# Two-layer trunk with mLSTM, differential attention, MLPs and RMS norms

A Trainium2 kernel in raw Bass, and a series of changes to it. Each change is traced through the code, then its result is given.

The kernel runs a residual trunk of 1024 channels by 1024 tokens: an mLSTM mixer and an MLP, then differential attention and an MLP, with norms between. Weight panels are loaded by DMA, split by Pool into high and low parts, multiplied by TensorE into the halves of `dps`, and evacuated by VectorE, which counts each half in `evac`. In attention, each head's query, key and value sit in `a_next`; ScalarE and VectorE split the query and key into `q_hi`, `q_lo` and `k_st`, and DMAs copy the query parts to the other 64 partitions. TensorE writes scores to `aps`, VectorE takes maxima and combines the two softmaxes, ScalarE exponentiates, and dense work for later panels is fed between the steps. Counting semaphores order all engines, and dependent VectorE instructions use the self-waiting `Chain`.

## The inputs

The reference program's inputs, by name, type and shape:

~~~text
x: float32 [1, 1024, 1024]
ln_mix: float32 [2, 1024]
ln_mlp: float32 [2, 1024]
w_up: float32 [2, 1024, 4096]
w_down: float32 [2, 4096, 1024]
ln_f: float32 [1024]
mlstm_w_in: float32 [1, 1024, 3080]
mlstm_b_gate: float32 [1, 8]
mlstm_norm: float32 [1, 1024]
mlstm_w_out: float32 [1, 1024, 1024]
diff_w_in: float32 [1, 1024, 3072]
diff_lam: float32 [1, 4, 64]
diff_norm: float32 [1, 128]
diff_w_out: float32 [1, 1024, 1024]
ssd_w_in: float32 [0, 1024, 6176]
ssd_conv_w: float32 [0, 4, 4096]
ssd_conv_b: float32 [0, 4096]
ssd_dt_bias: float32 [0, 32]
ssd_A_log: float32 [0, 32]
ssd_D: float32 [0, 32]
ssd_norm: float32 [0, 2048]
ssd_w_out: float32 [0, 2048, 1024]
~~~

## The kernel

This version passes the check below. Parts that the changes do not touch are left out, as marked.

~~~python
import math
import concourse.bass as bass
from concourse import mybir
from contextlib import ExitStack
import numpy as np
D = 1024
S = 1024
P = 128
NT = D // P
HALF = S // 2
NB = S // P
DFF = 4 * D
MH = 4
MV = D // MH
MQ = MV // 2
AH = 8
EPS = 1e-6
CAP = 15.0
NEG = -1e30
BATCHES = [-(-(m + 1) // 3) for m in range(NB)]
BEFORE = [sum(BATCHES[:m]) for m in range(NB)]
BATCH = sum(BATCHES)
RSQRT_LINKS = 9
FEED_AT = [(4, 0, 0), (2, 3, 2), (2, 2, 2), (1, 2, 2), (1, 2, 2), (0, 2, 1), (1, 2, 1), (1, 2, 1),
           (1, 4, 2)]
FEED = 3 * 16
assert sum(map(sum, FEED_AT[:NB])) < 40
SWAP_AT = [1, 3]
MAP = [slice(0, 64), slice(64, 128)]
LAM_INIT = 0.8 - 0.6 * math.exp(-0.3 * 1)
def rope_constants():
    dh = D // (2 * AH)
    inv = (np.float32(10000.0) ** (-np.arange(0, dh, 2, dtype=np.float32) / np.float32(dh))).astype(np.float32)
    ang = np.arange(S, dtype=np.float32)[None, :] * inv[:, None]
    c, s = np.cos(ang), np.sin(ang)
    return (np.concatenate([c, c, c, c], 0).astype(np.float32),
            np.concatenate([-s, s, -s, s], 0).astype(np.float32))
class Chain:
    def __init__(self, engine, sem):
        self.engine, self.sem, self.base, self.n = engine, sem, 0, 0
    def link(self, ins):
        ins.then_inc(self.sem, 1)
        self.n += 1
        self.engine.wait_ge(self.sem, self.base + self.n)
    def turn(self, start, index, per):
        self.base, self.n = start + index * per, 0
    def straight(self, start):
        self.base, self.n = start, 0
class Feed:
    def __init__(self, do, total):
        self.do, self.total, self.at = do, total, 0
    def __call__(self, n):
        end = min(self.at + n, self.total)
        self.do(self.at, end)
        self.at = end
def trunk(nc, x, ln_mix, ln_mlp, w_up, w_down, ln_f, m_w_in, m_b, m_norm, m_w_out,
          a_w_in, a_lam, a_norm, a_w_out, cos_t, sin_t, out):
    f32, f32r, i32 = mybir.dt.float32, mybir.dt.float32r, mybir.dt.int32
    ALU, ACT, AX = mybir.AluOpType, mybir.ActivationFunctionType, mybir.AxisListType
    ds = bass.ds
    G_GATE = 0
    G_MIX = [1, 1 + 24 + 8 + 64]
    G_OUT = [g + 24 for g in G_MIX]
    G_MLP = [g + 8 for g in G_OUT]
    LATE = [MV // P, 1]
    EARLY = [NT - n for n in LATE]
    HID_OUT = [0, 2 * LATE[0] + 64]
    HID_MLP = [n + 2 * late for n, late in zip(HID_OUT, LATE)]
    hspill = nc.dram_tensor("hspill", [P, NT, S], f32, kind="Internal").ap()
    with ExitStack() as ctx:
        def sem(name):
            return ctx.enter_context(nc.semaphore(name))
        def sb(name, shape, dt=f32, stack=ctx):
            return stack.enter_context(nc.sbuf_tensor(name, shape, dt))
        h = sb("h", [P, NT, S])
        rstd_bc = sb("rstd_bc", [P, 2, HALF])
        acc = sb("acc", [P, 2, HALF])
        relu = sb("relu", [P, 2, HALF])
        sq = sb("sq", [P, 2, HALF])
        ident = sb("ident", [P, P])
        ones = sb("ones", [P, P])
        mask_sl = sb("mask_sl", [P, P])
        mask_qk = sb("mask_qk", [P, P])
        gains = sb("gains", [P, 6 * NT + 1])
        again = sb("again", [P, 1])
        gbias = sb("gbias", [36, 2])
        small = sb("small", [P, 12, NB])
        rstd = sb("rstd", [P, NB])
        cols = sb("cols", [P, 3, NB, MH])
# ... lines 90 to 111 left out
        with ExitStack() as s:
# ... lines 113 to 119 left out
            cb = sb("cb", [P, 8, P], stack=s)
        two = (sb("two_hi", [P, NT, S], f32r), sb("two_lo", [P, NT, S], f32r))
        MIX_IN = [one, two]
        MLP_IN, MLP_HID = [two, one], [one, two]
        NORM_TO = [one, two, two, one]
        def flat(t):
            return t.rearrange("p a b -> p (a b)")
        sc, rowsel, rows = sq, relu, flat(acc[:, :, :])
        mv_cur, mk_cur, mq_cur = m_cur[:, 0:2], m_cur[:, 2], m_cur[:, 3]
        kw, em, pm, qs = (cb[:, 2 * j:2 * j + 2] for j in range(4))
        selrow = flat(cb[:, :, :])
        hnf = flat(hn[:, :, :])
        g_z = flat(rowsel[:, :, :])
        g_ti, g_tf, g_ex = (flat(sc[q:q + MH]) for q in (0, 32, 64))
        g_nlf, g_afloor, g_akey, g_astate = (flat(nm[q:q + MH]) for q in (0, 32, 64, 96))
        g_li, g_nb = hnf[0:MH, 0:S], hnf[0:MH, S:2 * S]
        g_m = m_cur[0:MH, 0]
        g_out = m_cur[:, 1]
        gain = gains[:, 0:5 * NT].rearrange("p (e t) -> p e t", t=NT)
        ROW = [0, 2, 1, 3, 4]
# ... lines 140 to 143 left out
        dps = ctx.enter_context(nc.psum_tensor("dps", [P, 2, HALF], f32))
        aps = ctx.enter_context(nc.psum_tensor("aps", [P, 4, HALF], f32))
        mps = ctx.enter_context(nc.psum_tensor("mps", [P, 2, HALF], f32))
# ... lines 147 to 188 left out
        def _(sp):
            def load_panel(g, slot, src):
                if g is not None:
                    sp.wait_ge(w_split, g - 2)
                sp.dma_start(w_raw[:, slot], src).then_inc(w_ld[slot], 16)
            def tiles(w, col):
                return w[:, ds(col, P)].rearrange("(t p) n -> p t n", p=P)
            x_v = x[0].rearrange("(n p) d -> p n d", p=P)
            def load_x(start, end):
                for d in range(start, end):
                    sp.dma_start(x_tok[:, :, d * P:(d + 1) * P],
                                 x_v[:, :, d * P:(d + 1) * P]).then_inc(x_ld[d], 16)
# ... lines 201 to 213 left out
            def mixer_loads(layer):
                def six(i, first=False):
                    g = G_MIX[layer] + 6 * i
                    for p in range(6):
# ... lines 218 to 275 left out
            sp.wait_ge(out_st, 16 * NB)
        @block.gpsimd
        def _(pool):
            nc.gpsimd.memset(w_raw[:, 0], 0.0).then_inc(const_ok, 1)
            nc.gpsimd.memset(ident[:, :], 0.0).then_inc(pool_chain, 1)
            nc.gpsimd.memset(mask_sl[:, :], 0.0).then_inc(pool_chain, 1)
            nc.gpsimd.memset(mask_qk[:, :], 0.0).then_inc(pool_chain, 1)
            nc.gpsimd.memset(ones[:, :], 1.0).then_inc(pool_chain, 1)
            pool.wait_ge(pool_chain, 4)
            nc.gpsimd.affine_select(out=ident[:, :], in_=ident[:, :], compare_op=ALU.not_equal,
                                    fill=1.0, base=0, pattern=[[-1, P]],
                                    channel_multiplier=1).then_inc(const_ok, 1)
            nc.gpsimd.affine_select(out=mask_sl[:, :], in_=mask_sl[:, :], compare_op=ALU.is_ge,
                                    fill=NEG, base=0, pattern=[[1, P]],
                                    channel_multiplier=-1).then_inc(const_ok, 1)
            nc.gpsimd.affine_select(out=mask_qk[:, :], in_=mask_qk[:, :], compare_op=ALU.is_ge,
                                    fill=NEG, base=0, pattern=[[-1, P]],
                                    channel_multiplier=1).then_inc(const_ok, 1)
            def split(g, slot, use, first=False):
                pool.wait_ge(w_ld[slot], 16 * use)
                if not first:
                    pool.wait_ge(half_done, 2 * (g - 1))
                nc.gpsimd.tensor_tensor(w_hi[:, slot], w_raw[:, slot],
                                        ones[:, :].unsqueeze(1).broadcast_to([P, NT, P]),
                                        ALU.mult).then_inc(pool_chain, 1)
                pool.wait_ge(pool_chain, 4 + g)
                nc.gpsimd.tensor_tensor(w_lo[:, slot], w_raw[:, slot], w_hi[:, slot].bitcast(f32),
                                        ALU.subtract).then_inc(w_split, 1)
            split(1, 1, 1, first=True)
            for n in range(2, 2 * NT):
                pool.wait_ge(emit_hi, n + 1)
                if n >= 4:
                    pool.wait_ge(x_added, n - 3)
                nc.gpsimd.tensor_tensor(acc[:, n % 2], acc[:, n % 2], sq[:, n % 2], ALU.add).then_inc(x_added, 1)
            split(2, 0, 1)
            def pairs(start, end):
                with pool.Fori(0, (end - start) // 2) as i:
                    split(start + 2 * i, 1, i + (start + 1) // 2)
                    split(start + 1 + 2 * i, 0, i + (start + 1) // 2)
# ... lines 315 to 328 left out
            def rotate(hd, j):
                x, partner = a_next[:, j], swap[:, j]
                pool.wait_ge(swapped[j], 64 * hd + 64)
                nc.gpsimd.tensor_tensor(partner, partner, sinb[:, :], ALU.mult).then_inc(pool_rot, 1)
                nc.gpsimd.tensor_tensor(x, x, cosb[:, :], ALU.mult).then_inc(pool_rot, 1)
                pool.wait_ge(pool_rot, 4 * hd + 2 * j + 2)
                nc.gpsimd.tensor_tensor(x, x, partner, ALU.add).then_inc(rot_ready, 1)
            def attention_head(i, a, more=True):
                g = 3 * (a + 1) + G_MIX[1]
                for p in range(3):
                    if p < 2:
                        rotate(2 * i + a, p)
                    if more:
                        split(g + p + 6 * i, (g + p) % 2, (g + p + 1) // 2 + 3 * i)
# ... lines 343 to 360 left out
        def _(pe):
            def half_panel(g, slot, half, hi, lo, ready=None, base=0, hook=None):
                if half == 0:
                    pe.wait_ge(w_split, g)
# ... lines 365 to 375 left out
                last.then_inc(half_done, 1)
            def dense(x_in, g0, slot0, start, end):
                for u in range(start, end):
                    p, half, k = u // 16, (u // 8) % 2, u % 8
                    g, slot = g0 + p, (slot0 + p) % 2
                    if k == 0:
                        if half == 0:
                            pe.wait_ge(w_split, g)
                        pe.wait_ge(evac, 2 * g + half - 1)
                    rh, rl = (t[:, k, half * HALF:(half + 1) * HALF] for t in x_in)
                    nc.tensor.matmul(dps[:, half], w_hi[:, slot, k], rh, start=(k == 0), stop=False)
                    nc.tensor.matmul(dps[:, half], w_lo[:, slot, k], rh, start=False, stop=False)
                    last = nc.tensor.matmul(dps[:, half], w_hi[:, slot, k], rl, start=False, stop=(k == NT - 1))
                    if k == NT - 1:
                        last.then_inc(half_done, 1)
# ... lines 391 to 398 left out
            def broadcast_rstd(e):
                pe.wait_ge(rstd_ready, e + 1)
                for j in range(NB):
                    last = nc.tensor.matmul(aps[:, j // 4, (j % 4) * P:(j % 4 + 1) * P],
                                            rstd[:, j:j + 1].broadcast_to([P, P]), ident[:, :],
                                            start=True, stop=True)
                last.then_inc(bc_done, 1)
            def first_panel(g, e):
                half_panel(g, g % 2, 0, *NORM_TO[e], act_ready, 16 * e)
                sum_squares(e)
                half_panel(g, g % 2, 1, *NORM_TO[e], act_ready, 16 * e,
                           hook=lambda: broadcast_rstd(e))
            def panels(g, slot0, n, hi, lo, ready=None, base=0, skip=0):
                for p in range(skip, n):
                    for half in range(2):
                        half_panel(g + p, (slot0 + p) % 2, half, hi, lo,
                                   ready if p == 0 else None, base)
            def mlp(layer):
                g0, e = G_MLP[layer], 2 * layer + 1
                s0 = g0 % 2
                A, H = MLP_IN[layer], MLP_HID[layer]
# ... lines 420 to 423 left out
                def down(c):
                    g = g0 + 16 * c + 8
                    panels(g, s0, 2, *H, ready=hid_ready, base=HID_MLP[layer] + 16 * c)
                    with pe.Fori(1, 4) as i:
                        panels(g + 2 * i, s0, 2, *H)
# ... lines 429 to 433 left out
            def out_tile(layer, half, k):
                g, slot, (hi, lo) = G_OUT[layer], G_OUT[layer] % 2, MIX_IN[layer]
                rh, rl = hi[:, k, half * HALF:(half + 1) * HALF], lo[:, k, half * HALF:(half + 1) * HALF]
                nc.tensor.matmul(dps[:, half], w_hi[:, slot, k], rh, start=(k == 0), stop=False)
                nc.tensor.matmul(dps[:, half], w_lo[:, slot, k], rh, start=False, stop=False)
                return nc.tensor.matmul(dps[:, half], w_hi[:, slot, k], rl, start=False, stop=(k == NT - 1))
            def early_tile(layer, k):
                if 0 <= k < EARLY[layer]:
                    if k == 0:
                        pe.wait_ge(w_split, G_OUT[layer])
                        pe.wait_ge(evac, 2 * G_OUT[layer])
                    pe.wait_ge(y_early, EARLY[0] * layer + k + 1)
                    for half in range(2):
                        out_tile(layer, half, k)
            def out_product(layer):
                g = G_OUT[layer]
                for half in range(2):
                    for k in range(EARLY[layer], NT):
                        pe.wait_ge(hid_ready, HID_OUT[layer] + LATE[layer] * half + k - EARLY[layer] + 1)
                        last = out_tile(layer, half, k)
                    last.then_inc(half_done, 1)
                panels(g, g % 2, 2, *MIX_IN[layer], skip=1)
                with pe.Fori(1, 4) as i:
                    panels(g + 2 * i, g % 2, 2, *MIX_IN[layer])
            pe.wait_ge(const_ok, 4)
            for s in range(NT + 2):
# ... lines 460 to 468 left out
                if s == 0:
                    pe.wait_ge(gain_ld, 16 * 5)
                    n_rows = 6 * NT + 1
                    nc.tensor.transpose(mps[:, 1, 0:n_rows], gain_rows,
                                        ident[0:n_rows, 0:n_rows]).then_inc(gain_done, 1)
                if s >= 2:
                    d = s - 2
# ... lines 476 to 489 left out
            def gate_transposes():
                pe.wait_ge(gate_act, 2)
                for c in range(NB):
                    last = nc.tensor.transpose(aps[:, c // 4, (c % 4) * P:(c % 4 + 1) * P],
                                               g_out[:, c * P:(c + 1) * P], ident[:, :])
                last.then_inc(gt_done, 1)
            def mlstm_core(hd, feed, early=lambda s: None):
                feed(8)
                pe.wait_ge(rowsel_ready, 2 * hd + 1)
# ... lines 499 to 508 left out
                for s in range(NB + 1):
                    if s < NB:
# ... lines 511 to 518 left out
                        nc.tensor.matmul(aps[:, b, 3 * P:4 * P], mk_cur[:, tok], mq_cur[:, tok],
                                         start=True, stop=True).then_inc(a_done, 1)
                        feed(3)
                    if s >= 1:
# ... lines 523 to 530 left out
                        nc.tensor.matmul(mps[:, 0, 0:MV + 1], kw[:, b], vt[:, b],
                                         start=True, stop=True).then_inc(n_done, 1)
                        feed(2 if s < NB else 20)
                        early(s)
# ... lines 535 to 549 left out
            def scores(hd, m, first=False):
                n = 8 * hd + m
                w = max(P * (m + 1), 2 * P)
                for c in range(2):
                    if not first:
                        pe.wait_ge(exp_done, 2 * (n - 1) + c + 1)
                    rows_ = slice(m * P, (m + 1) * P)
                    for o in range(0, w, HALF):
                        e = max(min(w, o + HALF), o + 2 * P)
                        to = aps[:, 2 * c + o // HALF, 0:e - o]
                        nc.tensor.matmul(to, q_hi[:, c, rows_], k_st[:, c, o:e], start=True, stop=False)
                        last = nc.tensor.matmul(to, q_lo[:, c, rows_], k_st[:, c, o:e],
                                                start=False, stop=True)
                    last.then_inc(s_done, 1)
            def attention_start(hd, feed, first=False):
                pe.wait_ge(q_repeated, 64 * hd + 64)
                pe.wait_ge(qk_ready, hd + 1)
                scores(hd, 0, first)
                feed(FEED)
                if not first:
                    attention_end(hd - 1)
                    pe.wait_ge(oy_out, 2 * hd)
                pe.wait_ge(evac, 2 * (G_MIX[1] + 3 * hd + 3))
                for n in range(NB):
                    last = nc.tensor.transpose(mps[:, n // 4, (n % 4) * P:(n % 4 + 1) * P],
                                               a_next[:, 2, n * P:(n + 1) * P], ident[:, :])
                last.then_inc(vt_done, 1)
            def attention_end(hd):
                pe.wait_ge(on_ready, hd + 1)
                for n in range(NB):
                    last = nc.tensor.transpose(mps[:, n // 4, (n % 4) * P:(n % 4 + 1) * P],
                                               o8[:, n], ident[:, :])
                last.then_inc(oy_done, 1)
            def attention_core(hd, feed, early):
                feed(FEED_AT[0][0])
                for s in range(1, NB + 1):
                    if s < NB:
                        scores(hd, s)
                    feed(FEED_AT[s][0])
                    m, n = s - 1, 8 * hd + s - 1
                    pe.wait_ge(comb_ready, n + 1)
                    if m == 0:
                        pe.wait_ge(vt_ready, hd + 1)
                    else:
                        pe.wait_ge(o_out, n)
                    for t in range(BATCHES[m]):
                        u = BEFORE[m] + t
                        if u >= 2:
                            pe.wait_ge(t_out, BATCH * hd + u - 1)
                        for j in range(3 * t, min(3 * t + 3, m + 1)):
                            last = nc.tensor.transpose(mps[:, u % 2, (j % 3) * P:(j % 3 + 1) * P],
                                                       ee[:, 0, j * P:(j + 1) * P], ident[:, :])
                        last.then_inc(t_done, 1)
                    feed(FEED_AT[s][1])
                    pe.wait_ge(t_out, BATCH * hd + BEFORE[m] + BATCHES[m])
                    for j in range(m + 1):
                        last = nc.tensor.matmul(mps[:, 0, 3 * P:4 * P], at[:, j],
                                                vtok[:, j], start=(j == 0), stop=(j == m))
                    last.then_inc(pv_done, 1)
                    feed(FEED_AT[s][2])
                    early(s)
            first_panel(G_MIX[1], 2)
            panels(G_MIX[1], G_MIX[1] % 2, 4, *two, skip=1)
            def one_head(i, a, total=FEED):
                g = G_MIX[1] + 3 * (a + 1) + 1
                feed = Feed(lambda u, v: dense(two, g + 6 * i, g % 2, u, v), total)
                attention_core(2 * i + a, feed, lambda s: None)
                attention_start(2 * i + a + 1, feed)
            attention_start(0, lambda n: None, first=True)
            with pe.Fori(0, AH // 2 - 1) as i:
                for a in range(2):
                    one_head(i, a)
            one_head(AH // 2 - 1, 0, total=2 * 16)
            attention_core(AH - 1, lambda n: None, lambda s: early_tile(1, s - (NB + 1 - EARLY[1])))
            attention_end(AH - 1)
            out_product(1)
            mlp(1)
            sum_squares(4)
            for n in range(NB):
# ... lines 629 to 636 left out
        def _(act):
# ... lines 638 to 642 left out
            def emit(e, d, half, n, ready, value):
                cut = slice(half * HALF, (half + 1) * HALF)
                act.wait_ge(ready, value)
                if e == 0 and n >= 4:
                    act.wait_ge(x_added, n - 3)
                elif e > 0:
                    act.wait_ge(act_ready, n - 1)
                src = h[:, d, cut]
                nc.scalar.activation((acc if e == 0 and d == 0 else sq)[:, half], src, ACT.Square)
                to = fin if e == 4 else NORM_TO[e][0]
                nc.scalar.activation(to[:, d, cut], src, ACT.Copy,
                                     scale=gain[:, ROW[e], d:d + 1]).then_inc(emit_hi, 1)
            ch = Chain(act, act_chain)
            def split_y(layer):
                if layer == 0:
                    act.wait_ge(y_out, 4 * MH)
                else:
                    act.wait_ge(oy_out, 2 * AH)
                for half in range(2):
                    for t in range(EARLY[layer], NT):
                        cut = slice(half * HALF, (half + 1) * HALF)
                        nc.scalar.activation(MIX_IN[layer][0][:, t, cut], h[:, t, cut], ACT.Copy).then_inc(ysplit, 1)
            def emissions(e, g):
                for d in range(NT):
                    for half in range(2):
                        emit(e, d, half, 16 * e + 2 * d + half,
                             evac, 2 * (g + d) + half + 1)
# ... lines 670 to 702 left out
            def mlstm_core(hd):
# ... lines 704 to 707 left out
                for s in range(NB + 1):
                    if s < NB:
# ... lines 710 to 713 left out
                        nc.scalar.activation(kw[:, b], aps[:, b, 0:P], ACT.Copy, scale=cols[:, 2, c, ds(hd, 1)])
                        nc.scalar.activation(vt[:, b, 0:MV], aps[:, b, P:3 * P], ACT.Copy).then_inc(v_ready, 1)
                        if c >= 2:
                            act.wait_ge(p_ready, n - 1)
                        nc.scalar.activation(em[:, b], nm[:, c // 4, (c % 4) * P:(c % 4 + 1) * P], ACT.Exp,
                                             bias=cols[:, 0, c, ds(hd, 1)]).then_inc(e_ready, 1)
                    if s >= 1:
# ... lines 721 to 723 left out
                        nc.scalar.activation(mps[:, 1, b * MV:(b + 1) * MV], aps[:, 2 + b, 0:MV], ACT.Square,
                                             accum_out=small[:, 3, c:c + 1]).then_inc(num_out, 1)
            with act.Fori(0, MH) as hd:
                mlstm_core(hd)
            split_y(0)
            emissions(1, G_OUT[0])
            mlp(0)
            act.wait_ge(half_done, 2 * G_MIX[1])
            act.dma_start(cosb[:, :], cos_t).then_inc(cs_ld, 16)
            act.dma_start(sinb[:, :], sin_t).then_inc(cs_ld, 16)
            def swap_halves(hd, j):
                act.wait_ge(evac, 2 * (G_MIX[1] + 3 * hd + j + 1))
                for q, r in enumerate([32, 0, 96, 64]):
                    act.dma_start(swap[32 * q:32 * q + 32, j], a_next[r:r + 32, j]).then_inc(swapped[j], 16)
            def split_q(hd):
                act.wait_ge(rot_ready, 2 * hd + 1)
                for c in range(2):
                    nc.scalar.activation(q_hi[MAP[c], c], a_next[MAP[c], 0], ACT.Copy).then_inc(qk_hi, 1)
            def split_k(hd):
                act.wait_ge(rot_ready, 2 * hd + 2)
                for c in range(2):
                    nc.scalar.activation(k_st[MAP[c], c], a_next[MAP[c], 1], ACT.Copy).then_inc(qk_hi, 1)
            def repeat_q(hd):
                act.wait_ge(qk_hi, 4 * hd + 2)
                for c in range(2):
                    act.dma_start(q_hi[MAP[1 - c], c].bitcast(f32), q_hi[MAP[c], c].bitcast(f32)).then_inc(q_repeated, 16)
                act.wait_ge(q_lo_ready, hd + 1)
                for c in range(2):
                    act.dma_start(q_lo[MAP[1 - c], c].bitcast(f32), q_lo[MAP[c], c].bitcast(f32)).then_inc(q_repeated, 16)
            def exponentials(hd, m):
                n, w = 8 * hd + m, P * (m + 1)
                for c in range(2):
                    act.wait_ge(max_ready, 2 * n + c + 1)
                    if m >= 1 and c == 0:
                        act.wait_ge(t_done, BATCH * hd + BEFORE[m])
                    nc.scalar.activation(ee[:, c, 0:w], flat(aps[:, 2 * c:2 * c + 2])[:, 0:w],
                                         ACT.Exp, bias=small[:, 7 + c, m:m + 1],
                                         accum_out=small[:, 9 + c, m:m + 1]).then_inc(exp_done, 1)
            def attention_start(hd):
                exponentials(hd, 0)
                act.wait_ge(vt_done, hd + 1)
                for j in range(2):
                    last = nc.scalar.activation(vtok[:, 4 * j:4 * j + 4],
                                                mps[:, j].rearrange("p (n d) -> p n d", d=P), ACT.Copy)
                last.then_inc(vt_ready, 1)
            def attention_core(hd, more):
                for s in range(1, NB + 1):
                    m, n = s - 1, 8 * hd + s - 1
                    if s == NB and more:
                        split_q(hd + 1)
                    for t in range(BATCHES[m]):
                        u = BEFORE[m] + t
                        k = min(3, m + 1 - 3 * t)
                        act.wait_ge(t_done, BATCH * hd + u + 1)
                        if m >= 1 and t == 0:
                            act.wait_ge(pv_done, n)
                        nc.scalar.activation(at[:, 3 * t:3 * t + k],
                                             mps[:, u % 2, 0:k * P].rearrange("p (n d) -> p n d", d=P),
                                             ACT.Copy).then_inc(t_out, 1)
                    if s < NB:
                        exponentials(hd, s)
                    elif more:
                        split_k(hd + 1)
                        repeat_q(hd + 1)
                    b = m % 2
                    act.wait_ge(pv_done, n + 1)
                    nc.scalar.activation(o8[:, m], mps[:, 0, 3 * P:4 * P], ACT.Copy,
                                         scale=small[:, 11, m:m + 1])
                    nc.scalar.activation(acc[:, b, 0:P], mps[:, 0, 3 * P:4 * P], ACT.Square,
                                         scale=small[:, 11, m:m + 1],
                                         accum_out=small[:, 3, m:m + 1]).then_inc(o_out, 1)
                    if s in SWAP_AT and more:
                        swap_halves(hd + 1, SWAP_AT.index(s))
                if more:
                    attention_start(hd + 1)
            swap_halves(0, 0)
            swap_halves(0, 1)
            split_q(0)
            split_k(0)
            repeat_q(0)
            attention_start(0)
            with act.Fori(0, AH - 1) as hd:
                attention_core(hd, True)
            attention_core(AH - 1, False)
            split_y(1)
            emissions(3, G_OUT[1])
            mlp(1)
        @block.vector
        def _(dve):
            ch = Chain(dve, dve_chain)
            def emit(e, d, half, n):
                cut = slice(half * HALF, (half + 1) * HALF)
                hi, lo = NORM_TO[e] if e < 4 else (None, None)
                dve.wait_ge(emit_hi, n + 1)
                if e == 0:
                    nc.vector.scalar_tensor_tensor(lo[:, d, cut], h[:, d, cut], gain[:, ROW[e], d:d + 1],
                                                   hi[:, d, cut].bitcast(f32), ALU.mult,
                                                   ALU.subtract).then_inc(act_ready, 1)
                    return
                add = nc.vector.tensor_tensor(acc[:, half], acc[:, half], sq[:, half], ALU.add)
                if e == 4:
                    add.then_inc(act_ready, 1)
                else:
                    nc.vector.scalar_tensor_tensor(lo[:, d, cut], h[:, d, cut], gain[:, ROW[e], d:d + 1],
                                                   hi[:, d, cut].bitcast(f32), ALU.mult,
                                                   ALU.subtract).then_inc(act_ready, 1)
# ... lines 830 to 839 left out
            def norm(e):
                dve.wait_ge(ss_done, e + 1)
                ch.link(nc.vector.tensor_scalar(small[:, 0], mps[:, 0, 0:NB], 1.0 / D, EPS, ALU.mult, ALU.add))
                rsqrt(small[:, 0], rstd[:, :], small[:, 1]).then_inc(rstd_ready, 1)
                if e < 4:
                    dve.wait_ge(bc_done, e + 1)
                    nc.vector.tensor_copy(rstd_bc[:, 0], aps[:, 0])
                    ch.link(nc.vector.tensor_copy(rstd_bc[:, 1], aps[:, 1]))
            def take(g, half, dst, scale=1.0):
                dve.wait_ge(half_done, 2 * g + half + 1)
                nc.vector.scalar_tensor_tensor(dst, dps[:, half], scale, rstd_bc[:, half], ALU.mult,
                                               ALU.mult).then_inc(evac, 1)
            def add_h(g, d, half):
                cut = slice(half * HALF, (half + 1) * HALF)
                dve.wait_ge(half_done, 2 * g + half + 1)
                nc.vector.tensor_tensor(h[:, d, cut], h[:, d, cut], dps[:, half:half + 1] if
                                        isinstance(d, bass.DynSlice) else dps[:, half],
                                        ALU.add).then_inc(evac, 1)
            def split_y(layer):
                hi, lo = MIX_IN[layer]
                for half in range(2):
                    for t in range(EARLY[layer], NT):
                        n = LATE[layer] * half + t - EARLY[layer]
                        cut = slice(half * HALF, (half + 1) * HALF)
                        dve.wait_ge(ysplit, 2 * LATE[0] * layer + n + 1)
                        nc.vector.tensor_tensor(lo[:, t, cut], h[:, t, cut],
                                                hi[:, t, cut].bitcast(f32),
                                                ALU.subtract).then_inc(hid_ready, 1)
            def out_product(layer):
                nc.vector.memset(acc[:, :, :], 0.0)
                for d in range(NT):
                    dve.wait_ge(reloaded, 16 * (8 * layer + NT))
                    for half in range(2):
                        add_h(G_OUT[layer] + d, d, half)
                        emit(2 * layer + 1, d, half, 16 * (2 * layer + 1) + 2 * d + half)
            def mlp(layer):
                g0 = G_MLP[layer]
                def up(c, f):
                    for half in range(2):
# ... lines 879 to 881 left out
                        nc.vector.scalar_tensor_tensor(relu[:, half], dps[:, half], 0.0, rstd_bc[:, half],
                                                       ALU.max, ALU.mult).then_inc(evac, 1)
                        dve.wait_ge(sq_ready, 64 * layer + 16 * c + 2 * f + half + 1)
                        hi, lo = MLP_HID[layer]
# ... lines 886 to 906 left out
            for s in range(NT + 1):
                if s < NT:
                    dve.wait_ge(xt_done, s + 1)
                    for half in range(2):
                        nc.vector.tensor_copy(h[:, s, half * HALF:(half + 1) * HALF],
                                              aps[:, 2 * (s % 2) + half]).then_inc(xt_copied, 1)
                if s == 0:
                    dve.wait_ge(gain_done, 1)
                    nc.vector.tensor_copy(gains[:, :], mps[:, 1, 0:6 * NT + 1]).then_inc(gain_ready, 1)
                    dve.wait_ge(gate_ld, 32)
                    ch.link(nc.vector.tensor_copy(w_hi[:, 0], w_raw[:, 0]))
                    nc.vector.tensor_tensor(w_lo[:, 0], w_raw[:, 0], w_hi[:, 0].bitcast(f32),
                                            ALU.subtract).then_inc(gate_split, 1)
                    dve.wait_ge(gain_ready, 1)
                if s >= 1:
                    for half in range(2):
                        emit(0, s - 1, half, 2 * (s - 1) + half)
            for half in range(2):
                dve.wait_ge(half_done, half + 1)
                last = nc.vector.tensor_copy(g_z[0:32 + MH, half * HALF:(half + 1) * HALF],
                                             dps[0:32 + MH, half])
                last.then_inc(evac, 1)
            dve.wait_ge(evac, 2)
            norm(0)
            def mlstm_takes(hd, start, end):
                dsts = [(m_next[:, 0], 1.0), (m_next[:, 1], 1.0), (m_next[:, 2], 1.0),
                        (m_next[:, 3], MQ ** -0.5), (mo[:, 0], 1.0), (mo[:, 1], 1.0)]
# ... lines 934 to 947 left out
            nc.vector.tensor_reduce(lamc[:, 2:4], pairs.rearrange("p (a b) -> p a b", a=2),
                                    AX.X, ALU.add).then_inc(lam_sums, 1)
            nc.vector.tensor_scalar(again[:, 0:1], gains[:, 6 * NT:6 * NT + 1], 1.0 - LAM_INIT, None, ALU.mult)
            nc.vector.memset(g_out, 0.0)
# ... lines 952 to 983 left out
            ch.link(last)
            nc.vector.memset(small[:, 0, 0:1], 0.0).then_inc(gates_ready, 1)
            def mlstm_core(hd, feed):
                dve.wait_ge(evac, 2 * (G_MIX[0] + 6 * hd + 4))
                nc.vector.tensor_scalar(flat(rowsel[:, :, :]), rows, ident[:, ds(hd, 1)], None,
                                        ALU.mult).then_inc(rowsel_ready, 1)
# ... lines 990 to 1004 left out
                for s in range(NB + 1):
# ... lines 1006 to 1015 left out
                    if s >= 1:
                        c, n, b = s - 1, 8 * hd + s - 1, (s - 1) % 2
                        dve.wait_ge(n_done, n + 1)
                        nc.vector.scalar_tensor_tensor(st[:, 1 - b], st[:, b],
                                                       sc[:, c // 4, (c % 4 + 1) * P - 1:(c % 4 + 1) * P],
                                                       mps[:, 0, 0:MV + 1], ALU.mult,
                                                       ALU.add).then_inc(st_ready, 1)
                        feed(2 if s < NB else 6)
                dve.wait_ge(num_out, 8 * hd + 8)
# ... lines 1025 to 1047 left out
            PER_HEAD = 9 + RSQRT_LINKS
            dve.wait_ge(gate_act, 2)
            start = ch.base + ch.n
            with dve.Fori(0, MH - 1) as hd:
# ... lines 1052 to 1054 left out
                assert ch.n == PER_HEAD
                feed(6 * 16)
            ch.straight(start + PER_HEAD * (MH - 1))
            mlstm_core(MH - 1, lambda n: None)
            split_y(0)
            out_product(0)
            mlp(0)
            dve.wait_ge(lam_exp, 1)
            ch.link(nc.vector.tensor_tensor(lamc[:, 2:3], lamc[:, 1:2], lamc[:, 0:1], ALU.subtract))
            ch.link(nc.vector.tensor_scalar(lamc[:, 0:1], lamc[:, 2:3], -LAM_INIT, None, ALU.add))
            norm(2)
            def attention_takes(p0, j0, start, end):
                for u in range(start, end):
                    if u % 8 == 7:
                        p, half = u // 16, (u // 8) % 2
                        j = (j0 + p) % 3
                        take(G_MIX[1] + p0 + p, half, a_next[:, j, half * HALF:(half + 1) * HALF],
                             64 ** -0.5 if j == 0 else 1.0)
            def split_qk(hd):
                for c in range(2):
                    dve.wait_ge(qk_hi, 4 * hd + c + 1)
                    last = nc.vector.tensor_tensor(q_lo[MAP[c], c], a_next[MAP[c], 0],
                                                   q_hi[MAP[c], c].bitcast(f32), ALU.subtract)
                last.then_inc(q_lo_ready, 1)
                for c in range(2):
                    dve.wait_ge(qk_hi, 4 * hd + c + 3)
                    last = nc.vector.tensor_tensor(k_st[MAP[1 - c], c], a_next[MAP[c], 1],
                                                   k_st[MAP[c], c].bitcast(f32), ALU.subtract)
                last.then_inc(qk_ready, 1)
                dve.wait_ge(q_lo_ready, hd + 1)
            def mask_and_max(hd, m):
                n, w = 8 * hd + m, P * (m + 1)
                for c in range(2):
                    dve.wait_ge(s_done, 2 * n + c + 1)
                    diag = aps[:, 2 * c + m // 4, (m % 4) * P:(m % 4 + 1) * P]
                    ch.link(nc.vector.tensor_tensor(diag, diag, mask_qk[:, :], ALU.add))
                    nc.vector.tensor_reduce(small[:, 7 + c, m:m + 1], flat(aps[:, 2 * c:2 * c + 2])[:, 0:w],
                                            AX.X, ALU.max, negate=True).then_inc(max_ready, 1)
            def combine(hd, m):
                n, w = 8 * hd + m, P * (m + 1)
                dve.wait_ge(exp_done, 2 * n + 2)
                nc.vector.reciprocal(small[:, 11, m:m + 1], small[:, 9, m:m + 1])
                ch.link(nc.vector.reciprocal(small[:, 0, m:m + 1], small[:, 10, m:m + 1]))
                ch.link(nc.vector.tensor_scalar(small[:, 1, m:m + 1], small[:, 0, m:m + 1],
                                                small[:, 9, m:m + 1], lamc[:, 0:1], ALU.mult, ALU.mult))
                nc.vector.scalar_tensor_tensor(ee[:, 0, 0:w], ee[:, 1, 0:w], small[:, 1, m:m + 1],
                                               ee[:, 0, 0:w], ALU.mult, ALU.add).then_inc(comb_ready, 1)
            def attention_core(hd, feed, more):
                feed(FEED_AT[0][0])
                for s in range(1, NB):
                    mask_and_max(hd, s)
                    combine(hd, s)
                    feed(sum(FEED_AT[s]))
                if more:
                    split_qk(hd + 1)
                dve.wait_ge(o_out, 8 * hd + 8)
                ch.link(nc.vector.tensor_scalar(small[:, 4], small[:, 3], 1.0 / (D // AH), EPS, ALU.mult,
                                                ALU.add))
                ch.link(rsqrt(small[:, 4], small[:, 2], small[:, 5]))
                nc.vector.tensor_tensor(o8, o8, small[:, 2].unsqueeze(2).broadcast_to([P, NB, P]),
                                        ALU.mult).then_inc(on_ready, 1)
                if more:
                    mask_and_max(hd + 1, 0)
                dve.wait_ge(oy_done, hd + 1)
                dve.wait_ge(spilled, 32)
                for half in range(2):
                    nc.vector.tensor_scalar(flat(h[:, ds(hd, 1), half * HALF:(half + 1) * HALF]),
                                            mps[:, half], again[:, 0:1], None, ALU.mult).then_inc(oy_out, 1)
                if more:
                    combine(hd + 1, 0)
                    feed(FEED)
            attention_takes(0, 0, 0, 3 * 16)
            split_qk(0)
            attention_takes(0, 0, 3 * 16, 4 * 16)
            mask_and_max(0, 0)
            combine(0, 0)
            def one_head(hd, total=FEED):
                attention_core(hd, Feed(lambda u, v: attention_takes(3 * hd + 4, 1, u, v), total), True)
            PER_HEAD = 2 + 4 * NB + RSQRT_LINKS
            start = ch.base + ch.n
            with dve.Fori(0, AH - 2) as hd:
                ch.turn(start, hd, PER_HEAD)
                one_head(hd)
                assert ch.n == PER_HEAD
            ch.straight(start + PER_HEAD * (AH - 2))
            one_head(AH - 2, total=2 * 16)
            attention_core(AH - 1, lambda n: None, False)
            split_y(1)
            out_product(1)
            mlp(1)
            norm(4)
            dve.wait_ge(rstd_ready, 5)
            for n in range(NB):
                for j in range(2):
                    dve.wait_ge(ft_done, 2 * n + j + 1)
                    nc.vector.tensor_scalar(fout[:, n, j * HALF:(j + 1) * HALF], aps[:, 2 * (n % 2) + j],
                                            rstd[:, n:n + 1], None, ALU.mult).then_inc(f_out, 1)
_INS = ["x", "ln_mix", "ln_mlp", "w_up", "w_down", "ln_f", "mlstm_w_in", "mlstm_b_gate", "mlstm_norm",
        "mlstm_w_out", "diff_w_in", "diff_lam", "diff_norm", "diff_w_out"]
def kernel(**inputs):
# ... lines 1155 to 1160 left out
    for name, a in given:
        arrays[f"in_{name}"] = a
        args.append(nc.dram_tensor(f"in_{name}", a.shape, mybir.dt.from_np(a.dtype), kind="ExternalInput").ap())
    args.append(nc.dram_tensor("out", (1, S, D), mybir.dt.float32, kind="ExternalOutput").ap())
# ... lines 1165 to 1167 left out
~~~

## The check

Each version is built for the chip and then run in the instruction-level simulator with its race detector on. The run must end, and the outputs must be finite and agree with the reference within bounds. A version can fail by a data race (a PSUM bank conflict among them), a semaphore race, a deadlock, NaN or inf, wrong values, a read of memory that it has not written, or a refusal by the build. The simulator fills memory that was never written with NaN and refuses most reads of bytes that still belong to an earlier tile.

## Change 1, to the kernel above

~~~diff
--- before.py
+++ after.py
@@ -22,7 +22,7 @@
 BATCH = sum(BATCHES)
 RSQRT_LINKS = 9
 FEED_AT = [(4, 0, 0), (2, 3, 2), (2, 2, 2), (1, 2, 2), (1, 2, 2), (0, 2, 1), (1, 2, 1), (1, 2, 1),
-           (1, 4, 2)]
+           (1, 4, 4)]
 FEED = 3 * 16
 assert sum(map(sum, FEED_AT[:NB])) < 40
 SWAP_AT = [1, 3]
@@ -735,11 +735,10 @@
                 act.wait_ge(evac, 2 * (G_MIX[1] + 3 * hd + j + 1))
                 for q, r in enumerate([32, 0, 96, 64]):
                     act.dma_start(swap[32 * q:32 * q + 32, j], a_next[r:r + 32, j]).then_inc(swapped[j], 16)
-            def split_q(hd):
+            def split_qk(hd):
                 act.wait_ge(rot_ready, 2 * hd + 1)
                 for c in range(2):
                     nc.scalar.activation(q_hi[MAP[c], c], a_next[MAP[c], 0], ACT.Copy).then_inc(qk_hi, 1)
-            def split_k(hd):
                 act.wait_ge(rot_ready, 2 * hd + 2)
                 for c in range(2):
                     nc.scalar.activation(k_st[MAP[c], c], a_next[MAP[c], 1], ACT.Copy).then_inc(qk_hi, 1)
@@ -769,8 +768,6 @@
             def attention_core(hd, more):
                 for s in range(1, NB + 1):
                     m, n = s - 1, 8 * hd + s - 1
-                    if s == NB and more:
-                        split_q(hd + 1)
                     for t in range(BATCHES[m]):
                         u = BEFORE[m] + t
                         k = min(3, m + 1 - 3 * t)
@@ -783,8 +780,7 @@
                     if s < NB:
                         exponentials(hd, s)
                     elif more:
-                        split_k(hd + 1)
-                        repeat_q(hd + 1)
+                        split_qk(hd + 1)
                     b = m % 2
                     act.wait_ge(pv_done, n + 1)
                     nc.scalar.activation(o8[:, m], mps[:, 0, 3 * P:4 * P], ACT.Copy,
@@ -795,11 +791,11 @@
                     if s in SWAP_AT and more:
                         swap_halves(hd + 1, SWAP_AT.index(s))
                 if more:
+                    repeat_q(hd + 1)
                     attention_start(hd + 1)
             swap_halves(0, 0)
             swap_halves(0, 1)
-            split_q(0)
-            split_k(0)
+            split_qk(0)
             repeat_q(0)
             attention_start(0)
             with act.Fori(0, AH - 1) as hd:
@@ -1081,7 +1077,6 @@
                     last = nc.vector.tensor_tensor(k_st[MAP[1 - c], c], a_next[MAP[c], 1],
                                                    k_st[MAP[c], c].bitcast(f32), ALU.subtract)
                 last.then_inc(qk_ready, 1)
-                dve.wait_ge(q_lo_ready, hd + 1)
             def mask_and_max(hd, m):
                 n, w = 8 * hd + m, P * (m + 1)
                 for c in range(2):
~~~

The change merges ScalarE's `split_q` and `split_k`, moves `repeat_q` after the last step, raises the last `FEED_AT` entry and drops VectorE's closing `q_lo_ready` wait. Two things are to be checked: whether the waits around `repeat_q`, `q_lo_ready` and `q_repeated` form no cycle, and whether each `take` into `a_next[:, 0]` is ordered after the `q_lo` subtractions that read it.

ScalarE's `repeat_q(hd + 1)` needs `qk_hi` from its own earlier `split_qk(hd + 1)` and `q_lo_ready` from VectorE. VectorE's `split_qk(hd + 1)` waits only on `qk_hi` and stands before its `o_out` wait. The four DMAs give 64 counts of `q_repeated` ahead of `attention_start(hd + 1)`. TensorE's feeds now reach 47 of 48 units, and unit 40 needs only the take of unit 31, which VectorE makes within its 38. No cycle forms.

At startup VectorE runs `split_qk(0)` and then `attention_takes(0, 0, 3 * 16, 4 * 16)`. Unit 55 gives p = 3, half 0 and j = (0 + 3) % 3 = 0, so the take overwrites `a_next[:, 0, 0:512]`. It waits for `half_done` at 2 * 100 + 1 = 201, a TensorE count that says nothing of `q_lo`. The earlier waits, `qk_hi` at 3 and 4, come from ScalarE's key copies, which precede `repeat_q(0)`.

With the closing wait gone, nothing orders this write after the `q_lo` subtractions' read. VectorE's strict FIFO and two intervening 1024-column subtractions would protect a chip; the check's race rule is broken.

Verdict: it fails with a data race.

Result: the version failed with a data race.

~~~text
RaceCondition: Single-core race (core 0)
WRITE(a_next) without proper synchronization with prior op READ(a_next) which is DVE instruction #685, but this WRITE is only synchronized with DVE instructions through #683.
Prior Instruction I-8357 : DVE TensorTensor wait:S[qk_hi]>=1 out=[dt.float32r@q_lo_set:[[2048, 64], [1, 1024]]] in=[dt.float32@a_next_set:[[3072, 64], [1, 1024]], dt.float32@q_hi_set:[[2048, 64], [1, 1024]]] op=AluOpType.subtract 
[cut]
~~~

## Change 2, to the kernel above

~~~diff
--- before.py
+++ after.py
@@ -80,7 +80,8 @@
         ident = sb("ident", [P, P])
         ones = sb("ones", [P, P])
         mask_sl = sb("mask_sl", [P, P])
-        mask_qk = sb("mask_qk", [P, P])
+        mask_qk = sb("mask_qk", [P, 3, P], f32r)
+        ident_r = sb("ident_r", [P, P], f32r)
         gains = sb("gains", [P, 6 * NT + 1])
         again = sb("again", [P, 1])
         gbias = sb("gbias", [36, 2])
@@ -128,6 +129,7 @@
         mv_cur, mk_cur, mq_cur = m_cur[:, 0:2], m_cur[:, 2], m_cur[:, 3]
         kw, em, pm, qs = (cb[:, 2 * j:2 * j + 2] for j in range(4))
         selrow = flat(cb[:, :, :])
+        mask_raw = selrow[:, 0:3 * P].rearrange("p (a b) -> p a b", b=P)
         hnf = flat(hn[:, :, :])
         g_z = flat(rowsel[:, :, :])
         g_ti, g_tf, g_ex = (flat(sc[q:q + MH]) for q in (0, 32, 64))
@@ -279,7 +281,7 @@
             nc.gpsimd.memset(w_raw[:, 0], 0.0).then_inc(const_ok, 1)
             nc.gpsimd.memset(ident[:, :], 0.0).then_inc(pool_chain, 1)
             nc.gpsimd.memset(mask_sl[:, :], 0.0).then_inc(pool_chain, 1)
-            nc.gpsimd.memset(mask_qk[:, :], 0.0).then_inc(pool_chain, 1)
+            nc.gpsimd.memset(mask_raw, 0.0).then_inc(pool_chain, 1)
             nc.gpsimd.memset(ones[:, :], 1.0).then_inc(pool_chain, 1)
             pool.wait_ge(pool_chain, 4)
             nc.gpsimd.affine_select(out=ident[:, :], in_=ident[:, :], compare_op=ALU.not_equal,
@@ -288,7 +290,7 @@
             nc.gpsimd.affine_select(out=mask_sl[:, :], in_=mask_sl[:, :], compare_op=ALU.is_ge,
                                     fill=NEG, base=0, pattern=[[1, P]],
                                     channel_multiplier=-1).then_inc(const_ok, 1)
-            nc.gpsimd.affine_select(out=mask_qk[:, :], in_=mask_qk[:, :], compare_op=ALU.is_ge,
+            nc.gpsimd.affine_select(out=mask_raw[:, 1], in_=mask_raw[:, 1], compare_op=ALU.is_ge,
                                     fill=NEG, base=0, pattern=[[-1, P]],
                                     channel_multiplier=1).then_inc(const_ok, 1)
             def split(g, slot, use, first=False):
@@ -558,6 +560,11 @@
                         e = max(min(w, o + HALF), o + 2 * P)
                         to = aps[:, 2 * c + o // HALF, 0:e - o]
                         nc.tensor.matmul(to, q_hi[:, c, rows_], k_st[:, c, o:e], start=True, stop=False)
+                        if o // HALF == m // 4:
+                            a = max(m % 4 - 1, 0)
+                            b = 1 if m % 4 == 0 else 0
+                            nc.tensor.matmul(aps[:, 2 * c + o // HALF, a * P:(a + 2) * P], ident_r[:, :],
+                                             mask_qk[:, b:b + 2], start=False, stop=False)
                         last = nc.tensor.matmul(to, q_lo[:, c, rows_], k_st[:, c, o:e],
                                                 start=False, stop=True)
                     last.then_inc(s_done, 1)
@@ -1082,27 +1089,25 @@
                                                    k_st[MAP[c], c].bitcast(f32), ALU.subtract)
                 last.then_inc(qk_ready, 1)
                 dve.wait_ge(q_lo_ready, hd + 1)
-            def mask_and_max(hd, m):
+            def row_max(hd, m):
                 n, w = 8 * hd + m, P * (m + 1)
                 for c in range(2):
                     dve.wait_ge(s_done, 2 * n + c + 1)
-                    diag = aps[:, 2 * c + m // 4, (m % 4) * P:(m % 4 + 1) * P]
-                    ch.link(nc.vector.tensor_tensor(diag, diag, mask_qk[:, :], ALU.add))
                     nc.vector.tensor_reduce(small[:, 7 + c, m:m + 1], flat(aps[:, 2 * c:2 * c + 2])[:, 0:w],
                                             AX.X, ALU.max, negate=True).then_inc(max_ready, 1)
             def combine(hd, m):
                 n, w = 8 * hd + m, P * (m + 1)
                 dve.wait_ge(exp_done, 2 * n + 2)
-                nc.vector.reciprocal(small[:, 11, m:m + 1], small[:, 9, m:m + 1])
                 ch.link(nc.vector.reciprocal(small[:, 0, m:m + 1], small[:, 10, m:m + 1]))
                 ch.link(nc.vector.tensor_scalar(small[:, 1, m:m + 1], small[:, 0, m:m + 1],
                                                 small[:, 9, m:m + 1], lamc[:, 0:1], ALU.mult, ALU.mult))
+                nc.vector.reciprocal(small[:, 11, m:m + 1], small[:, 9, m:m + 1])
                 nc.vector.scalar_tensor_tensor(ee[:, 0, 0:w], ee[:, 1, 0:w], small[:, 1, m:m + 1],
                                                ee[:, 0, 0:w], ALU.mult, ALU.add).then_inc(comb_ready, 1)
             def attention_core(hd, feed, more):
                 feed(FEED_AT[0][0])
                 for s in range(1, NB):
-                    mask_and_max(hd, s)
+                    row_max(hd, s)
                     combine(hd, s)
                     feed(sum(FEED_AT[s]))
                 if more:
@@ -1114,7 +1119,7 @@
                 nc.vector.tensor_tensor(o8, o8, small[:, 2].unsqueeze(2).broadcast_to([P, NB, P]),
                                         ALU.mult).then_inc(on_ready, 1)
                 if more:
-                    mask_and_max(hd + 1, 0)
+                    row_max(hd + 1, 0)
                 dve.wait_ge(oy_done, hd + 1)
                 dve.wait_ge(spilled, 32)
                 for half in range(2):
@@ -1126,11 +1131,11 @@
             attention_takes(0, 0, 0, 3 * 16)
             split_qk(0)
             attention_takes(0, 0, 3 * 16, 4 * 16)
-            mask_and_max(0, 0)
+            row_max(0, 0)
             combine(0, 0)
             def one_head(hd, total=FEED):
                 attention_core(hd, Feed(lambda u, v: attention_takes(3 * hd + 4, 1, u, v), total), True)
-            PER_HEAD = 2 + 4 * NB + RSQRT_LINKS
+            PER_HEAD = 2 + 2 * NB + RSQRT_LINKS
             start = ch.base + ch.n
             with dve.Fori(0, AH - 2) as hd:
                 ch.turn(start, hd, PER_HEAD)
~~~

The change adds the causal mask through a matmul of `ident_r` and `mask_qk` inside `scores`, removes VectorE's mask add, and moves one reciprocal in `combine`. Two things are to be checked: whether `PER_HEAD` equals the `ch.link` calls one head makes, and whether `ident_r` and all three blocks of `mask_qk` hold their values before `scores` reads them.

Per head, `combine` is called for seven steps and once for the next head, with two `ch.link` calls each: 16. The norm adds two links of its own and `RSQRT_LINKS` = 9. `row_max` has none, where the mask add linked twice in each of eight calls. So 2 + 2 * 8 + 9 = 27 matches `PER_HEAD`, and the chain's counts hold.

Pool zeroes `mask_raw` and cuts the causal triangle into `mask_raw[:, 1]`. The consumers are other tensors: `ident_r = sb("ident_r", [P, P], f32r)` and `mask_qk`, now `[P, 3, P]`. The diff declares and reads them but adds no write to either; its Pool lines write `mask_raw` and constants such as `ident`. No instruction copies either into `ident_r` or `mask_qk`.

The first use is `scores(0, 0, first)`. With m = 0 and o = 0 the test `o // HALF == m // 4` is true, a = 0 and b = 1, and the mask matmul reads `ident_r[:, :]` and blocks 1 and 2 of `mask_qk`. Both are unwritten. `ident_r`, the stationary operand, is loaded first, so it is met first. On a chip this product would add garbage to two blocks of each map's scores in every `scores` call.

Verdict: it reads memory that it has not written, or goes out of bounds.

Result: the version read memory that it had not written, or went out of bounds.

~~~text
RuntimeError: Attempt to read data for sbuf tensor ident_r (id: 15) accessed memory that's uninitialized
~~~

## Change 3, to the kernel above

~~~diff
--- before.py
+++ after.py
@@ -21,11 +21,9 @@
 BEFORE = [sum(BATCHES[:m]) for m in range(NB)]
 BATCH = sum(BATCHES)
 RSQRT_LINKS = 9
-FEED_AT = [(4, 0, 0), (2, 3, 2), (2, 2, 2), (1, 2, 2), (1, 2, 2), (0, 2, 1), (1, 2, 1), (1, 2, 1),
-           (1, 4, 2)]
-FEED = 3 * 16
-assert sum(map(sum, FEED_AT[:NB])) < 40
-SWAP_AT = [1, 3]
+FEED_AT = [(7, 0, 0), (3, 3, 3), (2, 2, 2), (1, 2, 2), (1, 2, 2), (0, 1, 1), (0, 1, 1), (0, 1, 1),
+           (1, 3, 6)]
+SWAP_AT = [2, 5]
 MAP = [slice(0, 64), slice(64, 128)]
 LAM_INIT = 0.8 - 0.6 * math.exp(-0.3 * 1)
 def rope_constants():
@@ -565,7 +563,7 @@
                 pe.wait_ge(q_repeated, 64 * hd + 64)
                 pe.wait_ge(qk_ready, hd + 1)
                 scores(hd, 0, first)
-                feed(FEED)
+                feed(3 * 16)
                 if not first:
                     attention_end(hd - 1)
                     pe.wait_ge(oy_out, 2 * hd)
@@ -609,17 +607,17 @@
                     feed(FEED_AT[s][2])
                     early(s)
             first_panel(G_MIX[1], 2)
-            panels(G_MIX[1], G_MIX[1] % 2, 4, *two, skip=1)
-            def one_head(i, a, total=FEED):
-                g = G_MIX[1] + 3 * (a + 1) + 1
-                feed = Feed(lambda u, v: dense(two, g + 6 * i, g % 2, u, v), total)
+            panels(G_MIX[1], G_MIX[1] % 2, 3, *two, skip=1)
+            def one_head(i, a):
+                g, slot = G_MIX[1] + 6 * i + 3 * (a + 1), (G_MIX[1] + 3 * (a + 1)) % 2
+                feed = Feed(lambda u, v: dense(two, g, slot, u, v), 3 * 16)
                 attention_core(2 * i + a, feed, lambda s: None)
                 attention_start(2 * i + a + 1, feed)
             attention_start(0, lambda n: None, first=True)
             with pe.Fori(0, AH // 2 - 1) as i:
                 for a in range(2):
                     one_head(i, a)
-            one_head(AH // 2 - 1, 0, total=2 * 16)
+            one_head(AH // 2 - 1, 0)
             attention_core(AH - 1, lambda n: None, lambda s: early_tile(1, s - (NB + 1 - EARLY[1])))
             attention_end(AH - 1)
             out_product(1)
@@ -735,11 +733,10 @@
                 act.wait_ge(evac, 2 * (G_MIX[1] + 3 * hd + j + 1))
                 for q, r in enumerate([32, 0, 96, 64]):
                     act.dma_start(swap[32 * q:32 * q + 32, j], a_next[r:r + 32, j]).then_inc(swapped[j], 16)
-            def split_q(hd):
+            def split_qk(hd):
                 act.wait_ge(rot_ready, 2 * hd + 1)
                 for c in range(2):
                     nc.scalar.activation(q_hi[MAP[c], c], a_next[MAP[c], 0], ACT.Copy).then_inc(qk_hi, 1)
-            def split_k(hd):
                 act.wait_ge(rot_ready, 2 * hd + 2)
                 for c in range(2):
                     nc.scalar.activation(k_st[MAP[c], c], a_next[MAP[c], 1], ACT.Copy).then_inc(qk_hi, 1)
@@ -769,8 +766,6 @@
             def attention_core(hd, more):
                 for s in range(1, NB + 1):
                     m, n = s - 1, 8 * hd + s - 1
-                    if s == NB and more:
-                        split_q(hd + 1)
                     for t in range(BATCHES[m]):
                         u = BEFORE[m] + t
                         k = min(3, m + 1 - 3 * t)
@@ -783,8 +778,7 @@
                     if s < NB:
                         exponentials(hd, s)
                     elif more:
-                        split_k(hd + 1)
-                        repeat_q(hd + 1)
+                        split_qk(hd + 1)
                     b = m % 2
                     act.wait_ge(pv_done, n + 1)
                     nc.scalar.activation(o8[:, m], mps[:, 0, 3 * P:4 * P], ACT.Copy,
@@ -795,11 +789,11 @@
                     if s in SWAP_AT and more:
                         swap_halves(hd + 1, SWAP_AT.index(s))
                 if more:
+                    repeat_q(hd + 1)
                     attention_start(hd + 1)
             swap_halves(0, 0)
             swap_halves(0, 1)
-            split_q(0)
-            split_k(0)
+            split_qk(0)
             repeat_q(0)
             attention_start(0)
             with act.Fori(0, AH - 1) as hd:
@@ -1063,12 +1057,11 @@
             ch.link(nc.vector.tensor_tensor(lamc[:, 2:3], lamc[:, 1:2], lamc[:, 0:1], ALU.subtract))
             ch.link(nc.vector.tensor_scalar(lamc[:, 0:1], lamc[:, 2:3], -LAM_INIT, None, ALU.add))
             norm(2)
-            def attention_takes(p0, j0, start, end):
+            def attention_takes(hd, start, end):
                 for u in range(start, end):
                     if u % 8 == 7:
-                        p, half = u // 16, (u // 8) % 2
-                        j = (j0 + p) % 3
-                        take(G_MIX[1] + p0 + p, half, a_next[:, j, half * HALF:(half + 1) * HALF],
+                        j, half = u // 16, (u // 8) % 2
+                        take(G_MIX[1] + 3 * hd + j, half, a_next[:, j, half * HALF:(half + 1) * HALF],
                              64 ** -0.5 if j == 0 else 1.0)
             def split_qk(hd):
                 for c in range(2):
@@ -1081,7 +1074,6 @@
                     last = nc.vector.tensor_tensor(k_st[MAP[1 - c], c], a_next[MAP[c], 1],
                                                    k_st[MAP[c], c].bitcast(f32), ALU.subtract)
                 last.then_inc(qk_ready, 1)
-                dve.wait_ge(q_lo_ready, hd + 1)
             def mask_and_max(hd, m):
                 n, w = 8 * hd + m, P * (m + 1)
                 for c in range(2):
@@ -1121,23 +1113,21 @@
                     nc.vector.tensor_scalar(flat(h[:, ds(hd, 1), half * HALF:(half + 1) * HALF]),
                                             mps[:, half], again[:, 0:1], None, ALU.mult).then_inc(oy_out, 1)
                 if more:
+                    feed(3 * 16)
                     combine(hd + 1, 0)
-                    feed(FEED)
-            attention_takes(0, 0, 0, 3 * 16)
+            attention_takes(0, 0, 2 * 16)
             split_qk(0)
-            attention_takes(0, 0, 3 * 16, 4 * 16)
+            attention_takes(0, 2 * 16, 3 * 16)
             mask_and_max(0, 0)
             combine(0, 0)
-            def one_head(hd, total=FEED):
-                attention_core(hd, Feed(lambda u, v: attention_takes(3 * hd + 4, 1, u, v), total), True)
             PER_HEAD = 2 + 4 * NB + RSQRT_LINKS
             start = ch.base + ch.n
-            with dve.Fori(0, AH - 2) as hd:
+            with dve.Fori(0, AH - 1) as hd:
                 ch.turn(start, hd, PER_HEAD)
-                one_head(hd)
+                feed = Feed(lambda u, v: attention_takes(hd + 1, u, v), 3 * 16)
+                attention_core(hd, feed, True)
                 assert ch.n == PER_HEAD
-            ch.straight(start + PER_HEAD * (AH - 2))
-            one_head(AH - 2, total=2 * 16)
+            ch.straight(start + PER_HEAD * (AH - 1))
             attention_core(AH - 1, lambda n: None, False)
             split_y(1)
             out_product(1)
~~~

The change makes each head project the next head's three panels, retunes `FEED_AT` and `SWAP_AT`, merges ScalarE's splits, moves `repeat_q` and drops a `q_lo_ready` wait. Two things are to be checked: whether every `take` into `a_next` follows the last read of the data it replaces, and whether the `evac`, `w_split` and `swapped` waits are all reachable under the new order.

VectorE takes at units 7 and 15 into `a_next[:, 0]`, 23 and 31 into `a_next[:, 1]`, 39 and 47 into `a_next[:, 2]`. Its feeds end at 7, 16, 22, 27, 32, 34, 36, 38, then 48. Query and key takes follow `mask_and_max(hd, 0)`, whose `s_done` stands behind `q_repeated` and `qk_ready`, hence behind `q_lo_ready` and both subtraction pairs. Startup's takes after `split_qk(0)` touch only `a_next[:, 2]`. Later value takes follow `dve.wait_ge(oy_done, hd + 1)`, which TensorE raises after its value transposes; its matmuls complete in program order.

TensorE starts units 16, 24, 32 and 40 in steps 2, 3, 5 and 8. They need takes 7, 15, 23 and 31, which VectorE makes in steps 1, 1, 3 and 4. `SWAP_AT = [2, 5]` needs takes 15 and 31; both precede the maxima that ScalarE's `exponentials` of steps 2 and 5 await, so `swapped` advances.

Pool's `split` of panel g waits for panel g - 2. Panel 103, between head 1's rotations, needs 101, finished at unit 31; 104 needs 102, finished at unit 47. Startup's 97 to 99 plus seven feeds of three end at 120.

Verdict: it passes the check.

Result: the version passed the check.
